# A change to a kernel

A Trainium2 kernel in raw Bass. Each change is traced through the code before it is run; then its result is given, and at the end why.

## The inputs

From the reference program:

~~~python
D_MODEL = 1024
BATCH = 1
SEQ = 256
DEPTH = 2
D_FF = 2816
N_EVEN = (DEPTH + 1) // 2
N_ODD = DEPTH // 2
N_ADA = 9
EPS = 1e-6
NEG_INF = -1e30
Q_BLOCK = 128
CONV_WIDTH = 512
CONV_GROUPS = 8
CONV_TAPS = 3
MLA_HEADS = 8
MLA_NOPE = 64
MLA_ROPE = 32
MLA_V = 64
Q_LORA = 256
KV_LORA = 128
ROPE_THETA = 10000.0
HY_IN = 3 * CONV_WIDTH + Q_LORA + KV_LORA + MLA_ROPE
HY_MIX = CONV_WIDTH + MLA_HEADS * MLA_V
NSA_HEADS = 16
NSA_KV_HEADS = 2
NSA_GROUP = NSA_HEADS // NSA_KV_HEADS
NSA_DK = 64
CMP_BLOCK = 32
CMP_STRIDE = 16
CMP_HID = 128
SLC_BLOCK = 64
N_SEL = 8
WINDOW = 512
FORCE_SCORE = 1e4
NSA_KV_W = 2 * NSA_KV_HEADS * NSA_DK
NSA_IN = NSA_HEADS * NSA_DK + 3 * NSA_KV_W + 3 * NSA_HEADS
N_MIXERS = 2
CONV_WIDTH_2 = 31
N_HEADS = 8
HEAD_DIM = 64
QK_WIDTH = N_HEADS * 2 * HEAD_DIM
V_WIDTH = N_HEADS * 2 * HEAD_DIM
RMS_EPS = 1e-6
SUBLN_EPS = 1e-5
LN_EPS = 1e-5
N_CONV_LAYERS = (DEPTH + 1) // 2
N_ATTN_LAYERS = DEPTH // 2
_drawn_inputs = setup_inputs
def setup_inputs(seed=0):
    out = dict(first_inputs(seed))
    for name, value in second_inputs(seed + 1).items():
        if name != "x":
            out[name + "_2"] = value
    return out
def setup_inputs(seed=0):
    import zlib
    import numpy as np
    out = dict(_drawn_inputs(seed))
    spreads = {}
    factors = {'norm_g': 3.615,
     'hy_q_norm': 8.0,
     'hy_kv_norm': 8.0,
     'nsa_cmp_pe': 21.264,
     'nsa_gate_b': 23.262,
     'attn_lambda_q1_2': 6.694,
     'attn_lambda_q2_2': 3.944,
     'conv_b_pw1_2': 2.667,
     'conv_ln_b_2': 2.809}
    for name, (base, spread) in spreads.items():
        noise = np.random.default_rng([zlib.crc32(name.encode()), seed]).standard_normal(out[name].shape)
        drawn = base * np.exp(spread * noise) if base else spread * noise
        out[name] = __import__('jax').numpy.asarray(drawn.astype(out[name].dtype))
    for name, factor in factors.items():
        out[name] = (out[name] * factor).astype(out[name].dtype)
    return out
~~~

## The kernel

This version passes the check below. Parts that the changes do not touch are left out, as marked.

~~~python
import math
from contextlib import ExitStack
import numpy as np
import concourse.bass as bass
from concourse import mybir
F32 = mybir.dt.float32
F32R = mybir.dt.float32r
BF16 = mybir.dt.bfloat16
I32 = mybir.dt.int32
ALU = mybir.AluOpType
ACT = mybir.ActivationFunctionType
AXX = mybir.AxisListType.X
P = 128
T = 256
TT = T // P
D = 1024
KD = D // P
# ... lines 18 to 21 left out
EPS = 1e-6
# ... lines 23 to 46 left out
NCMP = (T - 32) // 16 + 1
# ... lines 48 to 62 left out
class Count(dict):
    def take(self, name, n=1):
        v = self.get(name, 0)
        self[name] = v + n
        return v
def program(nc, x_in, pos_in, vec_in, con_in, ada_in, stream_in, out):
    ctx = ExitStack()
    with ctx:
        def sb(name, shape, dt=F32):
            return ctx.enter_context(nc.sbuf_tensor(name, shape, dt))
        def ps(name, shape):
            return ctx.enter_context(nc.psum_tensor(name, shape, F32))
        def sem(name):
            return ctx.enter_context(nc.semaphore(name))
# ... lines 77 to 82 left out
        hf = sb("hf", [P, KD, T])
# ... lines 84 to 87 left out
        g_hi = sb("g_hi", [P, 2 * T], F32R)
        g_lo = sb("g_lo", [P, 2 * T], F32R)
        z_hi = sb("z_hi", [P, 2 * T], F32R)
        z_lo = sb("z_lo", [P, 2 * T], F32R)
        rstd = sb("rstd", [P, T])
# ... lines 93 to 100 left out
        ones = {n: sb(f"ones{n}", [P, P]) for n in (1024, 256, 128)}
# ... lines 102 to 124 left out
        AB = ps("AB", [P, 2, 512])
        M = ps("M", [P, 512])
        N = ps("N", [P, 512])
        x_loaded = sem("x_loaded")
        vec_loaded = sem("vec_loaded")
        con_loaded = sem("con_loaded")
        pos_loaded = sem("pos_loaded")
        raw_in = [sem(f"raw_in{s}") for s in range(3)]
        hi_done = [sem(f"hi_done{s}") for s in range(3)]
        lo_done = [sem(f"lo_done{s}") for s in range(3)]
        used = [sem(f"used{s}") for s in range(3)]
        ada_in_ = [sem(f"ada_in{s}") for s in range(2)]
        ada_mac = sem("ada_mac")
        ada_cols = sem("ada_cols")
        ada_mod = sem("ada_mod")
        act_ready = sem("act_ready")
# ... lines 141 to 146 stand in the diff
        u_ready = sem("u_ready")
        hh_ready = sem("hh_ready")
        h_ready = sem("h_ready")
        silu_done = sem("silu_done")
        gf_done = sem("gf_done")
        ghi_done = sem("ghi_done")
        glo_done = sem("glo_done")
        dve_link = sem("dve_link")
        act_link = sem("act_link")
        stored = sem("stored")
        rope_in = sem("rope_in")
        rope_ready = sem("rope_ready")
        res_ready = sem("res_ready")
        read_act = sem("read_act")
        read_dve = sem("read_dve")
        u_copied = sem("u_copied")
# ... lines 163 to 199 left out
        block = ctx.enter_context(nc.Block())
        plan = [("begin",)]
        for n in range(6):
            layer, j = divmod(n, 3)
            plan.append(("norm", n))
            plan.append([("ffn", 2 * layer + j // 2), ("hybrid",) if layer == 0 else ("nsa",)][j == 1])
            plan.append(("add", n))
        plan.append(("final",))
        for n in range(6):
            layer, j = divmod(n, 3)
            plan.append(("norm", 6 + n))
            plan.append([("ffn", 4 + 2 * layer + j // 2), ("conformer",) if layer == 0 else ("diff",)][j == 1])
            plan.append(("add", 6 + n))
        plan.append(("end",))
        NSLAB = sum({"ffn": 3 * NSTEP, "hybrid": 14, "nsa": 16, "conformer": 12, "diff": 16}.get(kind, 0)
                    for kind, *_ in plan)
# ... lines 216 to 221 left out
        def out_bank(bt):
            return M if bt % 2 == 0 else N
# ... lines 224 to 229 left out
        def mla_groups():
            gs = []
            for t in range(TT):
                for h in range(0, 8, 2):
                    nk = (t + 1) * P
                    gs.append(dict(
                        units=[(qT[0:96, h + u, t * P:(t + 1) * P], kT[0:96, h + u, 0:nk],
                                [(t * P, ident_b[:, :], causal_b[:, :])]) for u in range(2)],
                        nk=nk, room=T, tiles=t + 1, batch=t, scale=1.0, sums=h,
# ... lines 239 to 265 left out
                                               [(t * P, ident_b[:, :], causal_b[:, :])]))
                                at = (branch - 1) * P + g * 64
                                gs.append(dict(units=us, nk=nk, room=T, tiles=t + 1, batch=bt, sums=h,
                                               pv=[((h + u) * 64, [vt[:, j, at:at + 64] for j in range(t + 1)])
                                                   for u in range(2)]))
                        bt += 1
            return gs
        def diff_groups():
            gs = []
            for t in range(TT):
                for h in range(8):
                    gs.append(dict(
                        units=[(qT[:, h, t * P:(t + 1) * P], kz[:, h, m, :],
                                [(0, slope_b[:, h, :], dist_b[:, t, :])]) for m in range(2)],
                        nk=T, room=T, tiles=TT, batch=t * 4 + h // 2, sums=(h % 2) * 2,
                        pv=[(((h % 2) * 2 + m) * P, [vt[:, j, h * P:(h + 1) * P] for j in range(TT)])
                            for m in range(2)]))
# ... lines 283 to 288 stand in the diff
            def load(slot, slab, n):
                if not isinstance(n, int) or n:
                    sp.wait_ge(lo_done[slot], n)
                sp.dma_start(raw[slot][:, :], stream_in[bass.ds(slab, 1), :, :].rearrange("a p n -> (a p) n")
                             ).then_inc(raw_in[slot], 16)
            def next_slab():
                j = c.take("slab")
                load(j % 3, j, j // 3)
            def load_ada(buf, q, done):
                if done is not None:
                    sp.wait_ge(ada_mac, done)
                sp.dma_start(ada_raw[:, buf, :], ada_in[bass.ds(q, 1), :, :].rearrange("a p n -> (a p) n")
                             ).then_inc(ada_in_[buf], 16)
            def begin():
                sp.dma_start(vec[:, :], vec_in).then_inc(vec_loaded, 16)
                load_ada(0, 0, None)
                sp.dma_start(x[:, :, :], x_in).then_inc(x_loaded, 16)
                load_ada(1, 1, None)
                sp.dma_start(hf[:, :, :].rearrange("p k t -> p (k t)")[:, 0:NCON], con_in).then_inc(con_loaded, 16)
# ... lines 308 to 310 left out
            def ffn(f):
# ... lines 312 to 316 left out
                j0 = c.take("slab", 3 * NSTEP - 2)
                ring = step_slots(j0)
                def step(i, ada):
                    for r, (slot, n) in enumerate(ring):
                        load(slot, i * 3 + (j0 - 3 + r), i + n)
# ... lines 322 to 335 left out
                c["slab"] -= 1
                next_slab()
            def mixer(n):
                for _ in range(n):
                    next_slab()
            def hybrid():
# ... lines 342 to 351 left out
            steps = {"begin": begin, "ffn": ffn, "hybrid": hybrid, "nsa": lambda: mixer(16),
                     "conformer": lambda: mixer(12), "diff": lambda: mixer(16), "end": end,
                     "add": lambda n: c.take("x_new", KD), "final": lambda: c.take("x_new", KD)}
            for kind, *a in plan:
                if kind in steps:
                    steps[kind](*a)
        @block.tensor
        def _(pe):
            c = Count()
            def slab():
                j = c.take("slab")
                pe.wait_ge(lo_done[j % 3], j // 3 + 1)
                return hi[j % 3], lo[j % 3], used[j % 3]
            def cols(q):
                pe.wait_ge(ada_mac, q * KD + KD)
                for j in range(PAIR):
                    mm = nc.tensor.matmul(M[:, j:j + 1], ada_acc[:, j * P:(j + 1) * P], one[:, 0:1],
                                          start=True, stop=True)
                mm.then_inc(ada_cols, 1)
            def begin():
# ... lines 372 to 383 stand in the diff
                for t in range(TT):
# ... lines 385 to 394 stand in the diff
            def up(first, ab, slot):
                for cc in range(2):
                    for k in range(KD):
                        if first and cc == 0:
                            wait_h(k)
                        at = k * 2 * P + cc * P
# ... lines 401 to 413 stand in the diff
                g0 = c.take("g", NSTEP)
                for ab in range(2):
                    j = c.take("slab")
                    pe.wait_ge(lo_done[j % 3], j // 3 + 1)
                    up(ab == 0, ab, j % 3)
                for b in range(4):
                    nc.tensor.matmul(Y[:, 2 * b:2 * b + 2, :].rearrange("p k t -> p (k t)"), zero_b[:, 0:P],
                                     zero_b[:, :], start=True, stop=False, skip_group_check=True)
                ring = step_slots(c.take("slab", 3 * NSTEP - 3))
                def steps(lo_i, hi_i, ada):
                    with pe.Fori(lo_i, hi_i) as i:
                        if ada:
                            cols(i + (q0 - 1))
                        pe.wait_ge(lo_done[ring[0][0]], i + (ring[0][1] + 1))
                        pe.wait_ge(gf_done, i + g0)
                        up(False, 0, ring[0][0])
                        pe.wait_ge(lo_done[ring[1][0]], i + (ring[1][1] + 1))
                        up(False, 1, ring[1][0])
                        pe.wait_ge(lo_done[ring[2][0]], i + (ring[2][1] + 1))
                        pe.wait_ge(glo_done, i + g0)
                        down(ring[2][0])
                if n_ada in (0, NSTEP):
                    steps(1, NSTEP, n_ada > 0)
                else:
                    steps(1, n_ada + 1, True)
                    steps(n_ada + 1, NSTEP, False)
                if n_ada == NSTEP:
                    cols(q0 + NSTEP - 1)
# ... lines 442 to 453 stand in the diff
                o = c.take("res")
                old = c.setdefault("hist", [])
                if o >= 2:
                    for s_, n_ in old[o - 2]:
                        pe.wait_ge(s_, n_)
                old.append([r if isinstance(r, tuple) else (READERS[r], c.take("read_" + r) + 1) for r in readers])
                return AB[:, o % 2, :]
            def halves(bank):
                return [bank[:, 0:T], bank[:, T:2 * T]]
            def all_read():
                pe.wait_ge(read_act, c["read_a"])
                pe.wait_ge(read_dve, c["read_d"])
            def features(outs, first=False):
                w_hi, w_lo, done = slab()
                for cc in range(2):
                    for k in range(KD):
# ... lines 470 to 472 left out
                        mm = mm3(outs[cc], w_hi[:, at:at + P], w_lo[:, at:at + P], h_hi[:, k, :], h_lo[:, k, :],
                                 k == 0, k == KD - 1)
                return mm.then_inc(done, 1)
            def tokens(outs, n):
                w_hi, w_lo, done = slab()
                for t in range(TT):
                    for k in range(KD):
                        mm = mm3(outs[t], h_hi[:, k, t * P:(t + 1) * P], h_lo[:, k, t * P:(t + 1) * P],
                                 w_hi[:, k * 2 * P:k * 2 * P + n], w_lo[:, k * 2 * P:k * 2 * P + n],
                                 k == 0, k == KD - 1)
                return mm.then_inc(done, 1)
# ... lines 484 to 487 left out
            def turn(n_chunks):
                for m in range(n_chunks // 2):
                    bank = result((h_ready, c["h"] + KD - n_chunks + 2 * m + 2))
                    for cc in range(2):
                        for t in range(TT):
                            at = (2 * m + cc) * P
                            mm = nc.tensor.transpose(bank[:, cc * T + t * P:cc * T + (t + 1) * P],
                                                     ot[:, t, at:at + P], ident[:, :])
                    mm.then_inc(turned, 1)
            def attention(groups, beside=None):
                g0 = c.take("grp", len(groups))
                b0 = c.take("batch", groups[-1]["batch"] + 1)
                def scores(g):
# ... lines 501 to 503 left out
                    for u, (q_ap, k_ap, bias) in enumerate(gr["units"]):
                        out_ = score_bank(G)[:, u * gr["room"]:u * gr["room"] + gr["nk"]]
                        nc.tensor.matmul(out_, q_ap, k_ap, start=True, stop=not bias)
                        for i, (b_at, l_ap, r_ap) in enumerate(bias):
                            mm = nc.tensor.matmul(out_[:, b_at:b_at + r_ap.shape[-1]], l_ap, r_ap, start=False,
                                                  stop=(i == len(bias) - 1))
                    mm.then_inc(s_ready, 1)
                def transposes(g):
# ... lines 512 to 516 left out
                    for u in range(len(gr["units"])):
                        for t in range(gr["tiles"]):
                            at = u * gr["room"] + t * P
                            mm = nc.tensor.transpose(turn_bank(G)[:, n * P:(n + 1) * P], pr[:, G % 3, at:at + P],
                                                     ident[:, :])
                            n += 1
                    mm.then_inc(t_ready, 1)
                def values(g):
# ... lines 525 to 530 left out
                    for out_at, vs in gr["pv"]:
                        out_ = out_bank(bt)[:, out_at:out_at + vs[0].shape[-1]]
                        for t, v_ap in enumerate(vs):
                            rows_ = v_ap.shape[0]
                            mm = nc.tensor.matmul(out_, pT[0:rows_, G % 2, n * P:(n + 1) * P], v_ap, start=(t == 0),
                                                  stop=(t == len(vs) - 1))
                            n += 1
                    mm.then_inc(pv_done, 1)
# ... lines 539 to 547 left out
            def hybrid():
# ... lines 549 to 552 left out
                stat(2, ones[256])
                pe.wait_ge(lat_u, 1)
                stat(1, ones[128], 2)
# ... lines 556 to 559 left out
                w_hi, w_lo, done = slab()
                pe.wait_ge(lat_ready, 2)
                for h in range(0, 8, 2):
                    outs = halves(result("a", "d"))
                    for cc in range(2):
                        for r in range(2):
                            at = r * D + (h + cc) * P
                            mm = mm3(outs[cc], w_hi[:, at:at + P], w_lo[:, at:at + P], g_hi[:, r * T:(r + 1) * T],
                                     g_lo[:, r * T:(r + 1) * T], r == 0, r == 1)
                    mm.then_inc(res_ready if h < 6 else done, 1)
                w_hi, w_lo, done = slab()
                for h in range(0, 8, 2):
                    outs = halves(result("a"))
                    for cc in range(2):
                        at = (h + cc) * P
                        mm = mm3(outs[cc], w_hi[:, at:at + P], w_lo[:, at:at + P], z_hi[:, 0:T], z_lo[:, 0:T],
                                 True, True)
                    mm.then_inc(res_ready, 1)
                for t in range(TT):
                    bank = result("d")
                    vh, vl = (s_[:, 0:8 * P].rearrange("p (h n) -> p h n", h=8)[:, :, 64:128] for s_ in (w_hi, w_lo))
                    mm = mm3(bank, z_hi[:, t * P:(t + 1) * P], z_lo[:, t * P:(t + 1) * P], vh, vl, True, True)
                    mm.then_inc(res_ready if t == 0 else done, 1)
# ... lines 583 to 589 left out
            def nsa():
# ... lines 591 to 599 left out
                for kv in range(2):
                    w_hi, w_lo, done = slab()
                    pe.wait_ge(cmp_in, 3)
                    bank = result("h")
                    th, tl = ((g_hi, g_lo), (z_hi, z_lo))[kv]
                    for n, (r_hi, r_lo) in enumerate((
# ... lines 606 to 608 left out
                        for j in range(16):
# ... lines 610 to 615 left out
                            mm = mm3(out_, w_hi[:, j * P:(j + 1) * P], w_lo[:, j * P:(j + 1) * P], a, b_,
                                     j == 0, j == 15)
                    mm.then_inc(done, 1)
                pe.wait_ge(hid_ready, 2)
                bank = result("a")
                nc.tensor.matmul(bank[:, 0:2 * NCMP], v("cmp_w2k", 0, 128), hid[:, 0, :], start=True, stop=True
                                 ).then_inc(res_ready, 1)
                bank = result("a")
                for g in range(2):
                    mm = nc.tensor.matmul(bank[0:NCMP, g * 64:(g + 1) * 64],
                                          hid[:, 1, :].rearrange("p (n g) -> p g n", g=2)[:, g, :],
                                          v("cmp_w2v", 0, 64), start=True, stop=True)
                mm.then_inc(res_ready, 1)
                all_read()
                attention(nsa_groups())
                pe.wait_ge(o_read, c["batch"])
                turn(8)
                out_product()
            def conformer():
                for j in range(8):
                    features(halves(result("c")), first=(j == 0))
                for k in range(KD):
# ... lines 638 to 644 stand in the diff
                    features(halves(result("a")), first=(j == 0))
                for j in range(8, 12):
                    tokens(halves(result("a")), 2 * P)
                pe.wait_ge(lam_in, 1)
                bank = result("e")
                nc.tensor.matmul(bank[:, 0:2], ones[128][:, :], small[:, 4:6], start=True, stop=True
                                 ).then_inc(res_ready, 1)
                all_read()
                attention(diff_groups())
                pe.wait_ge(ot_ready, TT)
                turn(8)
                out_product()
            steps = {"begin": begin, "norm": norm, "ffn": ffn, "add": add, "final": final, "hybrid": hybrid, "nsa": nsa,
                     "conformer": conformer, "diff": diff}
# ... lines 659 to 664 stand in the diff
            def link(ins):
                act_n = c.take("link") + 1
                ins.then_inc(act_link, 1)
                act.wait_ge(act_link, act_n)
            def split(slot, n):
                if not isinstance(n, int) or n:
                    act.wait_ge(used[slot], n)
                act.wait_ge(raw_in[slot], n * 16 + 16)
                nc.scalar.activation(hi[slot][:, :], raw[slot][:, :], ACT.Copy).then_inc(hi_done[slot], 1)
            def next_slab():
                if c.get("ahead", 0):
                    c["ahead"] -= 1
                else:
                    j = c.take("slab")
                    split(j % 3, j // 3)
            def ahead():
                n = min(2, NSLAB - c["slab"])
                for _ in range(n):
                    next_slab()
                c["ahead"] = n
            def begin():
# ... lines 686 to 688 left out
                nc.scalar.activation(sin_, qT[:, 1, :], ACT.Sin, scale=small[:, 3:4])
                nc.scalar.activation(cos_, qT[:, 3, :], ACT.Sin).then_inc(rope_ready, 1)
            def norm(n):
                s0 = c.take("sq", KD)
                u0 = c.take("u", KD)
                c.take("hh", KD)
                for k in range(KD):
# ... lines 696 to 701 left out
                    nc.scalar.activation(hf[:, k, :], x[:, k, :], ACT.Square).then_inc(sq_ready, 1)
                for k in range(KD):
                    act.wait_ge(u_ready, u0 + k + 1)
                    if n < 6:
                        nc.scalar.activation(h_hi[:, k, :], hf[:, k, :], ACT.Identity,
                                             bias=modv(n // 3, 3 * (n % 3), k)).then_inc(hh_ready, 1)
                    else:
                        nc.scalar.activation(h_hi[:, k, :], hf[:, k, :], ACT.Copy).then_inc(hh_ready, 1)
            def g_split(g, to=g_hi):
                act.wait_ge(gf_done, g + 1)
                nc.scalar.activation(to[:, :], gf[:, :], ACT.Copy).then_inc(ghi_done, 1)
            def ffn(f):
# ... lines 714 to 716 left out
                j0 = c.take("slab", 3 * NSTEP - 3)
                ring = step_slots(j0)
                b_ = (j0 - 1) % 3, (j0 - 1) // 3
                def step(i):
                    (sa, na), (sb_, nb), (sw, nw) = ring
                    split(sa, i + na)
                    act.wait_ge(used[b_[0]], i + b_[1])
                    nc.scalar.activation(silu[:, :], AB[:, A, :], ACT.Silu).then_inc(silu_done, 1)
                    split(sb_, i + nb)
                    split(sw, i + nw)
                    g_split(i + (g0 - 1))
                first = 1
                if j0 < 3:
                    step(1)
                    first = 2
                with act.Fori(first, NSTEP) as i:
                    step(i)
                j = c["slab"] - 2
                act.wait_ge(used[j % 3], j // 3 + 1)
                nc.scalar.activation(silu[:, :], AB[:, A, :], ACT.Silu).then_inc(silu_done, 1)
                next_slab()
                g_split(g0 + NSTEP - 1, z_hi)
                ahead()
            def add(n):
# ... lines 741 to 749 stand in the diff
                s0 = c.take("sq", KD)
                for k in range(KD):
                    act.wait_ge(x_new, c["x_new"] - KD + k + 1)
                    nc.scalar.activation(hf[:, k, :], x[:, k, :], ACT.Square).then_inc(sq_ready, 1)
                c.take("x_new", KD)
            def start_mixer():
                c["base"] = c["slab"] - c["ahead"]
            def ready(j):
                j += c["base"]
                act.wait_ge(used[j % 3], j // 3 + 1)
            def passing(n=1):
                act.wait_ge(res_ready, c.take("passing", n) + n)
            def halves(bank):
                return [bank[:, 0:T], bank[:, T:2 * T]]
            def bank():
                return AB[:, c.take("res") % 2, :]
# ... lines 766 to 788 left out
            def turn(n_chunks, gain_=None, first=0):
                for m in range(n_chunks // 2):
                    bk = bank()
                    act.wait_ge(turned, c.take("turned") + 1)
                    for cc in range(2):
                        k = first + 2 * m + cc
                        scale = 1.0 if gain_ is None else gain_
                        nc.scalar.activation(h_hi[:, k, :], halves(bk)[cc], ACT.Copy, scale=scale
                                             ).then_inc(hh_ready, 1)
            def hybrid():
# ... lines 799 to 802 left out
                for n, (to, k1) in enumerate(((0, 2), (2, 1))):
# ... lines 804 to 807 left out
                    for k in range(k1):
                        nc.scalar.activation(hf[:, to + k, :], vt[:, n, k * T:(k + 1) * T], ACT.Square
                                             ).then_inc(sq_ready, 1)
                    if n == 0:
                        next_slab()
                c.take("sq", 3)
                next_slab()
                for k in range(2):
                    act.wait_ge(lat_u, k + 1)
                    nc.scalar.activation(g_hi[:, k * T:(k + 1) * T], gf[:, k * T:(k + 1) * T], ACT.Copy
                                         ).then_inc(lat_hi, 1)
                act.wait_ge(lat_u, 3)
                nc.scalar.activation(z_hi[:, 0:T], hf[:, 3, :], ACT.Copy).then_inc(lat_hi, 1)
# ... lines 821 to 841 left out
                def w_out(slot):
# ... lines 843 to 848 left out
                for k in range(4):
                    nc.scalar.activation(h_hi[:, k, :], hf[:, 4 + k, :], ACT.Copy).then_inc(hh_ready, 1)
                turn(4, first=4)
                next_slab()
                ahead()
            def nsa():
# ... lines 855 to 857 left out
                for j in range(4):
                    ready(j)
                    read(nc.scalar.activation(qT[:, 2 * j:2 * j + 2, :].rearrange("p k t -> p (k t)"), bank(), ACT.Copy,
                                         scale=0.125))
                    next_slab()
                for kv in range(2):
                    ready(4 + kv)
                    bk = bank()
                    th = (g_hi, z_hi)[kv]
# ... lines 867 to 902 left out
                ahead()
            def conformer():
# ... lines 905 to 914 left out
                s0 = c.take("sq", KD)
                for k in range(KD):
                    act.wait_ge(cen_ready, k + 1)
                    nc.scalar.activation(hf[:, k, :], qT[:, k, :], ACT.Square).then_inc(sq_ready, 1)
                operand()
                for k in range(KD + 1):
                    if k < KD:
                        act.wait_ge(ln_u, k + 1)
                        nc.scalar.activation(kT[:, k, :], hf[:, k, :], ACT.Silu, bias=v("ln_b", k)).then_inc(ln_silu, 1)
# ... lines 924 to 927 left out
                ahead()
            def diff():
# ... lines 930 to 932 left out
                for j in range(4):
                    ready(j)
                    read(nc.scalar.activation(qT[:, 2 * j:2 * j + 2, :].rearrange("p k t -> p (k t)"), bank(), ACT.Copy,
                                         scale=0.125))
# ... lines 937 to 951 left out
                nc.scalar.activation(small[:, 6:8], bank()[:, 0:2], ACT.Exp, scale=float(P)).then_inc(lam_exp, 1)
# ... lines 953 to 956 left out
                ahead()
            steps = {"begin": begin, "norm": norm, "ffn": ffn, "add": add, "final": final, "hybrid": hybrid, "nsa": nsa,
                     "conformer": conformer, "diff": diff}
            for kind, *a in plan:
                if kind in steps:
                    steps[kind](*a)
        @block.vector
        def _(dve):
            c = Count()
            def link(ins):
                n = c.take("link") + 1
                ins.then_inc(dve_link, 1)
                dve.wait_ge(dve_link, n)
            def split(slot, n):
                dve.wait_ge(hi_done[slot], n + 1)
                nc.vector.tensor_tensor(lo[slot][:, :], raw[slot][:, :], hi[slot][:, :].bitcast(F32),
                                        ALU.subtract).then_inc(lo_done[slot], 1)
            def next_slab():
                if c.get("ahead", 0):
                    c["ahead"] -= 1
                else:
                    j = c.take("slab")
                    split(j % 3, j // 3)
            def ahead():
                n = min(2, NSLAB - c["slab"])
                for _ in range(n):
                    next_slab()
                c["ahead"] = n
            def mac(buf, q, n):
# ... lines 986 to 988 left out
                for k in range(1, KD):
                    dve.wait_ge(ada_mac, q * KD + k)
                    nc.vector.scalar_tensor_tensor(ada_acc[:, :], w[:, k, :], cact[:, k:k + 1], ada_acc[:, :],
                                                   ALU.mult, ALU.add).then_inc(ada_mac, 1)
            def mod_out(q):
# ... lines 994 to 996 left out
                nc.vector.tensor_tensor(mod[:, bass.ds(at, PAIR)], M[:, 0:PAIR], b, ALU.add).then_inc(ada_mod, 1)
            def begin():
                nc.vector.memset(one[:, :], 1.0)
                for n, t in ones.items():
# ... lines 1001 to 1005 left out
                for q in range(4):
                    mac(q % 2, q, q // 2)
                    mod_out(q)
                    if q == 0:
                        dve.wait_ge(con_loaded, 16)
                        con = hf[:, :, :].rearrange("p k t -> p (k t)")
# ... lines 1012 to 1025 left out
            def rope_angles():
# ... lines 1027 to 1034 left out
                link(nc.vector.tensor_scalar(ang, ang, small[:, 2:3], None, ALU.mult))
                link(nc.vector.tensor_scalar(turns, ang, 1 / (2 * pi), big, ALU.mult, ALU.add))
                link(nc.vector.tensor_scalar(turns, turns, -big, None, ALU.add))
                link(nc.vector.scalar_tensor_tensor(ang, turns, -c1, ang, ALU.mult, ALU.add))
                link(nc.vector.scalar_tensor_tensor(ang, turns, -c2, ang, ALU.mult, ALU.add))
                top = float(np.nextafter(np.float32(pi), np.float32(0)))
                link(nc.vector.tensor_scalar(ang, ang, top, -top, ALU.min, ALU.max))
                link(nc.vector.scalar_tensor_tensor(cos_in, ang, -1.0, ang, ALU.mult, ALU.max))
                nc.vector.tensor_scalar(cos_in, cos_in, -1.0, pi / 2, ALU.mult, ALU.add).then_inc(rope_in, 1)
            def rsqrt(y, value, t, done=None):
                link(nc.vector.tensor_scalar(y.bitcast(I32), value.bitcast(I32), -0.5, float(0x5f3759df),
                                             ALU.mult, ALU.add))
                for step in range(3):
                    link(nc.vector.tensor_tensor(t, value, y, ALU.mult))
                    link(nc.vector.scalar_tensor_tensor(t, t, -0.5, y, ALU.mult, ALU.mult))
                    last = nc.vector.scalar_tensor_tensor(y, t, 1.5, y, ALU.add, ALU.mult)
                    if step == 2 and done is not None:
# ... lines 1052 to 1058 stand in the diff
                dve.wait_ge(dve_link, c.take("link", 2) + 2)
                rsqrt(root[:, :], var[:, 0:TT], var[:, TT:2 * TT], root_ready if scale is None else None)
# ... lines 1061 to 1067 stand in the diff
                    dve.wait_ge(ada_mod, c["mod"])
                    link(nc.vector.scalar_tensor_tensor(gain[:, :], modv(l, 3 * j + 1, 0, KD), 1.0,
                                                        v("norm_g", n * KD, KD), ALU.add, ALU.mult))
                    g = gain[:, :]
# ... lines 1072 to 1084 stand in the diff
                        dve.wait_ge(hh_ready, hh0 + k)
                        if n < 6:
                            ins = nc.vector.scalar_tensor_tensor(
                                h_lo[:, j, :], hf[:, j, :], modv(n // 3, 3 * (n % 3), j),
                                h_hi[:, j, :].bitcast(F32), ALU.add, ALU.subtract)
                        else:
                            ins = nc.vector.tensor_tensor(h_lo[:, j, :], hf[:, j, :], h_hi[:, j, :].bitcast(F32),
                                                          ALU.subtract)
                        ins.then_inc(h_ready, 1)
            def gate_mul(g, last_gf=True):
                dve.wait_ge(silu_done, g + 1)
                if last_gf:
                    dve.wait_ge(glo_done, g)
                nc.vector.tensor_tensor(gf[:, :], silu[:, :], AB[:, B, :], ALU.mult).then_inc(gf_done, 1)
            def gate_lo(g, to_hi=g_hi, to_lo=g_lo):
                dve.wait_ge(ghi_done, g + 1)
                nc.vector.tensor_tensor(to_lo[:, :], gf[:, :], to_hi[:, :].bitcast(F32), ALU.subtract
                                        ).then_inc(glo_done, 1)
            def ffn(f):
# ... lines 1104 to 1108 left out
                ring = step_slots(c.take("slab", 3 * NSTEP - 3))
# ... lines 1110 to 1129 left out
                gate_mul(g0 + NSTEP - 1)
                next_slab()
                gate_lo(g0 + NSTEP - 1, z_hi, z_lo)
                ahead()
                if n_ada == NSTEP:
                    mod_out(q0 + NSTEP - 1)
                if n_ada:
                    c["mod"] = q0 + n_ada
            def add(n):
                c.take("x_new", KD)
                half = 0.5 if n % 3 != 1 else 1.0
                if n < 6:
                    dve.wait_ge(ada_mod, c["mod"])
                    g_src = modv(n // 3, 3 * (n % 3) + 2, 0, KD)
                else:
                    l, j = divmod(n - 6, 3)
# ... lines 1146 to 1154 stand in the diff
                rstd_of(EPS)
                for k in range(KD + 1):
                    if k < KD:
                        bias = v("b_pw2", k) if n == 7 else 0.0
                        ins = nc.vector.scalar_tensor_tensor(hf[:, k, :], Y[:, k, :], bias, rstd[:, :],
                                                             ALU.add, ALU.mult)
                        ins.then_inc(dve_link, 1)
                        c.take("link")
                    if k:
                        dve.wait_ge(dve_link, c["link"] - (1 if k < KD else 0))
                        nc.vector.scalar_tensor_tensor(x[:, k - 1, :], hf[:, k - 1, :], gate[:, k - 1:k],
                                                       x[:, k - 1, :], ALU.mult, ALU.add).then_inc(x_new, 1)
            def final():
                c.take("x_new", KD)
                rstd_of(EPS)
                for k in range(KD):
                    nc.vector.scalar_tensor_tensor(x[:, k, :], x[:, k, :], v("final_g", k), rstd[:, :],
                                                   ALU.mult, ALU.mult).then_inc(x_new, 1)
            def start_mixer():
                c["base"] = c["slab"] - c["ahead"]
            def ready(j):
                j += c["base"]
                dve.wait_ge(used[j % 3], j // 3 + 1)
# ... lines 1178 to 1213 left out
            def turn(n_chunks, gain_=None, first=0):
                for m in range(n_chunks // 2):
                    bk = bank()
                    dve.wait_ge(hh_ready, c["hh"] - KD + first + 2 * m + 2)
                    for cc in range(2):
                        k = first + 2 * m + cc
                        if gain_ is None:
# ... lines 1221 to 1226 left out
            def hybrid():
# ... lines 1228 to 1233 left out
                rstd_of(EPS, scale=float(96 ** -0.5))
                for k in range(2):
                    nc.vector.scalar_tensor_tensor(gf[:, k * T:(k + 1) * T], vt[:, 0, k * T:(k + 1) * T],
                                                   v("q_norm", k), rstd[:, :], ALU.mult, ALU.mult).then_inc(lat_u, 1)
                dve.wait_ge(lat_hi, 2)
                nc.vector.tensor_tensor(g_lo[:, :], gf[:, :], g_hi[:, :].bitcast(F32), ALU.subtract
                                        ).then_inc(lat_ready, 1)
                rstd_of(EPS)
                nc.vector.scalar_tensor_tensor(hf[:, 3, :], vt[:, 1, 0:T], v("kv_norm"), rstd[:, :], ALU.mult,
# ... lines 1243 to 1246 left out
                link(nc.vector.tensor_tensor(hf[64:96, 1, :], kr[64:96, :], cos_[64:96, :], ALU.mult))
                link(nc.vector.tensor_tensor(hf[64:96, 1, :], hf[64:96, 1, :], gf[64:96, 0:T], ALU.add))
                nc.vector.tensor_copy(kT[64:96, :, :], hf[64:96, 1, :].unsqueeze(1).to_broadcast([32, 8, T]))
                dve.wait_ge(lat_hi, 3)
                nc.vector.tensor_tensor(z_lo[:, 0:T], hf[:, 3, :], z_hi[:, 0:T].bitcast(F32), ALU.subtract
                                        ).then_inc(lat_ready, 1)
                next_slab()
                def conv(n):
# ... lines 1255 to 1258 left out
                    y = hf[:, 4 + n, :]
                    link(nc.vector.tensor_scalar(y, cu[:, n, 0:T], v("hy_conv", n), None, ALU.mult))
                    for tap in (1, 2):
                        link(nc.vector.scalar_tensor_tensor(y, cu[:, n, tap:tap + T], v("hy_conv", tap * 4 + n), y,
                                                            ALU.mult, ALU.add))
# ... lines 1264 to 1272 left out
                for h in range(0, 8, 2):
# ... lines 1274 to 1280 left out
                    link(nc.vector.tensor_tensor(qT[64:96, h:h + 2, :], qT[64:96, h:h + 2, :], g3, ALU.add))
# ... lines 1282 to 1295 left out
                def gate_b(m, j):
                    def run():
                        ready(j)
                        y = hf[:, 4 + 2 * m:6 + 2 * m, :].rearrange("p k t -> p (k t)")
# ... lines 1300 to 1302 left out
                def last():
                    next_slab()
                attention(mla_groups(), batch, {0: lambda: conv(3), 1: gate_b(0, 8), 2: gate_b(1, 9), 3: last})
                hh0 = c.take("hh", KD)
                c.take("h", KD)
                for k in range(4):
                    dve.wait_ge(hh_ready, hh0 + k + 1)
                    nc.vector.tensor_tensor(h_lo[:, k, :], hf[:, 4 + k, :], h_hi[:, k, :].bitcast(F32), ALU.subtract
# ... lines 1311 to 1313 left out
                ahead()
            def nsa():
# ... lines 1316 to 1322 left out
                for kv in range(2):
                    bk = bank()
                    th, tl = ((g_hi, g_lo), (z_hi, z_lo))[kv]
# ... lines 1326 to 1340 left out
                nc.vector.tensor_tensor(gates[:, :, :], bank()[:, 0:96].rearrange("p (a b) -> p a b", a=TT),
                                        v("gate_b", 0, 48).unsqueeze(1).to_broadcast([P, TT, 48]), ALU.add
# ... lines 1343 to 1352 left out
                def batch(b_, bt):
# ... lines 1354 to 1367 left out
                    if branch:
                        link(ins)
                        ins = nc.vector.tensor_tensor(o, o, gf[:, :], ALU.add)
# ... lines 1371 to 1377 left out
                ahead()
            def conformer():
# ... lines 1380 to 1384 left out
                def taps(j):
                    for tap in range(31):
                        for k in (j, j + 1):
                            src = upad[:, k, tap:tap + T]
                            n = c.take("link") if tap < 30 else c["link"]
                            if tap == 0:
                                ins = nc.vector.tensor_scalar(qT[:, k, :], src, v("w_dw", k), v("b_dw", k), ALU.mult,
                                                              ALU.add)
                            else:
                                dve.wait_ge(dve_link, n - 1 if tap < 30 else c["link"] - 1 + (k - j))
                                ins = nc.vector.scalar_tensor_tensor(qT[:, k, :], src, v("w_dw", tap * KD + k),
                                                                     qT[:, k, :], ALU.mult, ALU.add)
                            ins.then_inc(dve_link if tap < 30 else dw_done, 1)
                for j in range(8):
                    dve.wait_ge(u_copied, c.take("cu") + 1)
                    nc.vector.scalar_tensor_tensor(upad[:, j, 15:15 + T], bank()[:, 0:T], v("b_pw1", j),
                                                   silu[:, (j % 2) * T:(j % 2 + 1) * T], ALU.add, ALU.mult
# ... lines 1402 to 1408 left out
                link(nc.vector.tensor_copy(mu, N[:, 0:T]))
                for k in range(KD):
                    nc.vector.tensor_tensor(qT[:, k, :], qT[:, k, :], mu, ALU.subtract).then_inc(cen_ready, 1)
                rstd_of(1e-5)
                hh0 = c.take("hh", KD)
                c.take("h", KD)
                for k in range(KD):
                    nc.vector.scalar_tensor_tensor(hf[:, k, :], qT[:, k, :], v("ln_g", k), rstd[:, :], ALU.mult,
# ... lines 1417 to 1422 left out
                ahead()
            def diff():
# ... lines 1425 to 1434 left out
                link(nc.vector.tensor_scalar(small[:, 204:205], small[:, 7:8], small[:, 6:7], -LAMBDA_INIT,
                                             ALU.subtract, ALU.add))
                def batch(b_, bt):
# ... lines 1438 to 1443 left out
                    nc.vector.tensor_tensor(ot[:, t, hp * 2 * P:(hp + 1) * 2 * P].rearrange("p (h n) -> p h n", h=2),
                                            g4[:, 0:4:2, :], g4[:, 1:4:2, :], ALU.add).then_inc(o_read, 1)
                    dve.wait_ge(o_read, bt + 1)
                attention(diff_groups(), batch)
                for t in range(TT):
                    sq = hf[:, 4 * t:4 * t + 4, :].rearrange("p k t -> p (k t)")
                    o = ot[:, t, :]
                    link(nc.vector.tensor_tensor(sq, o, o, ALU.mult))
                    link(nc.vector.tensor_reduce(rec[:, 0:8], sq.rearrange("p (h n) -> p h n", h=8), AXX, ALU.add))
                    link(nc.vector.tensor_scalar(var[:, 0:8], rec[:, 0:8], 1.0 / P, 1e-5, ALU.mult, ALU.add))
# ... lines 1454 to 1461 left out
                ahead()
            c["mod"] = 4
            steps = {"begin": begin, "norm": norm, "ffn": ffn, "add": add, "final": final, "hybrid": hybrid, "nsa": nsa,
                     "conformer": conformer, "diff": diff}
            for kind, *a in plan:
                if kind in steps:
                    steps[kind](*a)
# ... lines 1469 to 1536 left out
def vectors(i):
# ... lines 1538 to 1552 left out
    for name, (_, n) in VEC.items():
# ... lines 1554 to 1566 left out
def kernel(**inputs):
# ... lines 1568 to 1571 left out
    args = [nc.dram_tensor(name, a.shape, mybir.dt.from_np(a.dtype), kind="ExternalInput").ap()
            for name, a in arrays.items()]
    out = nc.dram_tensor("out_t", (P, KD, T), F32, kind="ExternalOutput").ap()
# ... lines 1575 to 1577 left out
~~~

## The check

Each version is built for the chip and then run in the instruction-level simulator with its race detector on. The run must end, and the outputs must be finite and agree with the reference within bounds. A version can fail by a data race, a semaphore race, a deadlock, NaN or inf, wrong values, a read of memory that it has not written, or a refusal by the build. The simulator fills memory that was never written with NaN and refuses most reads of bytes that still belong to an earlier tile.

## Change 1, to the kernel above

~~~diff
--- before.py
+++ after.py
@@ -141,6 +141,8 @@
         const_ready = sem("const_ready")
         x_new = sem("x_new")
         sq_ready = sem("sq_ready")
+        pair_ready = sem("pair_ready")
+        y_ready = sem("y_ready")
         stat_ready = sem("stat_ready")
         root_ready = sem("root_ready")
         rstd_ready = sem("rstd_ready")
@@ -283,6 +285,15 @@
             return gs
         def step_slots(j):
             return [((j + r) % 3, (j + r) // 3 - 1) for r in range(3)]
+        def result_bank(eng, c, n, b):
+            last = c["slab"] - c["ahead"] - 1
+            if n % 3 == 1:
+                j = last - 3 + b
+                eng.wait_ge(used[j % 3], j // 3 + 1)
+            elif b < 3:
+                eng.wait_ge(y_ready, 3 * (n // 3 * 2 + n % 3 // 2) + b + 1)
+            else:
+                eng.wait_ge(used[last % 3], last // 3 + 1)
         @block.sync
         def _(sp):
             c = Count()
@@ -372,12 +383,12 @@
                 pe.wait_ge(const_ready, 1)
                 for q in range(4):
                     cols(q)
-            def stat(n_chunks, ones_, base=0):
-                s0 = c.take("sq", n_chunks)
+            def stat(n_chunks, ones_, base=0, done=sq_ready, every=1):
+                s0 = c.take("pair" if done is pair_ready else "sq", n_chunks)
                 for k in range(n_chunks):
-                    pe.wait_ge(sq_ready, s0 + k + 1)
+                    pe.wait_ge(done, s0 + k + 1)
                     for t in range(TT):
-                        mm = nc.tensor.matmul((M, N)[t][:, 0:1], hf[:, base + k, t * P:(t + 1) * P], ones_[:, 0:1],
+                        mm = nc.tensor.matmul((M, N)[t][:, 0:1], hf[:, base + every * k, t * P:(t + 1) * P], ones_[:, 0:1],
                                               start=(k == 0), stop=(k == n_chunks - 1))
                 mm.then_inc(stat_ready, 1)
                 pe.wait_ge(root_ready, c.take("stat") + 1)
@@ -385,10 +396,13 @@
                     mm = nc.tensor.matmul(N[:, t * P:(t + 1) * P], root[:, t:t + 1].to_broadcast([P, P]),
                                           ident[:, :], start=True, stop=True)
                 mm.then_inc(rstd_ready, 1)
+            def stat_pairs():
+                c.take("sq", KD)
+                stat(KD // 2, ones[1024], done=pair_ready, every=2)
             def norm(n):
                 if n == 0:
                     pe.wait_ge(ada_mod, 4)
-                stat(KD, ones[1024])
+                stat_pairs()
                 c.take("h", KD)
             def wait_h(k):
                 pe.wait_ge(h_ready, c["h"] - KD + k + 1)
@@ -401,13 +415,15 @@
                         mm = mm3(AB[:, ab, cc * T:(cc + 1) * T], hi[slot][:, at:at + P], lo[slot][:, at:at + P],
                                  h_hi[:, k, :], h_lo[:, k, :], k == 0, k == KD - 1)
                 mm.then_inc(used[slot], 1)
-            def down(slot, t_hi=g_hi, t_lo=g_lo):
+            def down(slot, t_hi=g_hi, t_lo=g_lo, last=False):
                 for n in range(KD):
                     for cc in range(2):
                         at = cc * D + n * P
                         mm = mm3(Y[:, n, :], hi[slot][:, at:at + P], lo[slot][:, at:at + P],
                                  t_hi[:, cc * T:(cc + 1) * T], t_lo[:, cc * T:(cc + 1) * T], False, False,
                                  skip_group_check=True)
+                    if last and n % 2 and n < KD - 1:
+                        mm.then_inc(y_ready, 1)
                 mm.then_inc(used[slot], 1)
             def ffn(f):
                 q0, n_ada = ADA_FFN.get(f, (0, 0))
@@ -442,12 +458,12 @@
                 j = c.take("slab")
                 pe.wait_ge(lo_done[j % 3], j // 3 + 1)
                 pe.wait_ge(glo_done, g0 + NSTEP)
-                down(j % 3, z_hi, z_lo)
+                down(j % 3, z_hi, z_lo, last=True)
             def add(n):
                 if n >= 6:
-                    stat(KD, ones[1024])
+                    stat_pairs()
             def final():
-                stat(KD, ones[1024])
+                stat_pairs()
             READERS = {"a": read_act, "d": read_dve, "c": cu_done, "y": yc_done, "h": hid_ready, "m": cmp_in,
                        "g": gate_in, "e": lam_exp}
             def result(*readers):
@@ -638,7 +654,7 @@
                     pe.wait_ge(dw_done, k + 1)
                     mm = nc.tensor.matmul(N[:, 0:T], ones[1024][:, :], qT[:, k, :], start=(k == 0), stop=(k == KD - 1))
                 mm.then_inc(mean_ready, 1)
-                stat(KD, ones[1024])
+                stat_pairs()
                 out_product()
             def diff():
                 for j in range(8):
@@ -659,6 +675,20 @@
             for kind, *a in plan:
                 if kind in steps:
                     steps[kind](*a)
+        @block.gpsimd
+        def _(pool):
+            c = Count()
+            def pairs():
+                s0 = c.take("sq", KD)
+                for k in range(0, KD, 2):
+                    pool.wait_ge(sq_ready, s0 + k + 2)
+                    nc.gpsimd.tensor_tensor(hf[:, k, :], hf[:, k, :], hf[:, k + 1, :], ALU.add
+                                            ).then_inc(pair_ready, 1)
+            for kind, *a in plan:
+                if kind in ("norm", "final", "conformer") or kind == "add" and a[0] >= 6:
+                    pairs()
+                elif kind == "hybrid":
+                    c.take("sq", 3)
         @block.scalar
         def _(act):
             c = Count()
@@ -741,9 +771,9 @@
                 c.take("x_new", KD)
                 if n >= 6:
                     s0 = c.take("sq", KD)
-                    j = c["slab"] - c["ahead"] - 1
-                    act.wait_ge(used[j % 3], j // 3 + 1)
                     for k in range(KD):
+                        if k % 2 == 0:
+                            result_bank(act, c, n, k // 2)
                         bias = v("b_pw2", k) if n == 7 else 0.0
                         nc.scalar.activation(hf[:, k, :], Y[:, k, :], ACT.Square, bias=bias).then_inc(sq_ready, 1)
             def final():
@@ -1052,7 +1082,7 @@
                         last.then_inc(done, 1)
                     else:
                         link(last)
-            def rstd_of(eps, scale=None):
+            def rstd_of(eps, scale=None, copy=True):
                 dve.wait_ge(stat_ready, c.take("stat") + 1)
                 for t, bank_ in enumerate((M, N)):
                     nc.vector.tensor_scalar(var[:, t:t + 1], bank_[:, 0:1], eps, None, ALU.add).then_inc(dve_link, 1)
@@ -1061,7 +1091,8 @@
                 if scale is not None:
                     nc.vector.tensor_scalar(root[:, :], root[:, :], scale, None, ALU.mult).then_inc(root_ready, 1)
                 dve.wait_ge(rstd_ready, c["stat"])
-                link(nc.vector.tensor_copy(rstd[:, :], N[:, 0:T]))
+                if copy:
+                    link(nc.vector.tensor_copy(rstd[:, :], N[:, 0:T]))
             def norm(n):
                 if n < 6:
                     l, j = divmod(n, 3)
@@ -1072,13 +1103,13 @@
                 else:
                     l, j = divmod(n - 6, 3)
                     g = v("mix_pre", l * KD, KD) if j == 1 else v("ffn_pre", (2 * l + j // 2) * KD, KD)
-                rstd_of(EPS)
+                rstd_of(EPS, copy=False)
                 u0 = c.take("u", KD)
                 hh0 = c.take("hh", KD)
                 c.take("h", KD)
                 for k in range(KD + 1):
                     if k < KD:
-                        nc.vector.scalar_tensor_tensor(hf[:, k, :], x[:, k, :], g[:, k:k + 1], rstd[:, :],
+                        nc.vector.scalar_tensor_tensor(hf[:, k, :], x[:, k, :], g[:, k:k + 1], N[:, 0:T],
                                                        ALU.mult, ALU.mult).then_inc(u_ready, 1)
                     if k:
                         j = k - 1
@@ -1146,9 +1177,9 @@
                     g_src = v("mix_post", l * KD, KD) if j == 1 else v("ffn_post", (2 * l + j // 2) * KD, KD)
                 link(nc.vector.tensor_scalar(gate[:, :], g_src, half, None, ALU.mult))
                 if n < 6:
-                    j = c["slab"] - c["ahead"] - 1
-                    dve.wait_ge(used[j % 3], j // 3 + 1)
                     for k in range(KD):
+                        if k % 2 == 0:
+                            result_bank(dve, c, n, k // 2)
                         nc.vector.scalar_tensor_tensor(x[:, k, :], Y[:, k, :], gate[:, k:k + 1], x[:, k, :],
                                                        ALU.mult, ALU.add).then_inc(x_new, 1)
                     return
~~~

### Trace

1. Hunks in order.
 - Semaphores `pair_ready` and `y_ready` are added.
 - `result_bank(eng, c, n, b)` waits per Y bank, on `used[...]` for mixers and on `y_ready` for ffn banks 0 to 2.
 - `stat` gains `done` and `every`. It reads `hf[:, base + every * k]` and writes column 0 of M and N.
 - `stat_pairs` takes 8 of "sq" and runs 4 chunks on `pair_ready`. It is used in norm, add (n >= 6), final and conformer.
 - `down(..., last)` increments `y_ready` after n = 1, 3, 5.
 - A gpsimd block adds `hf[:, k+1]` into `hf[:, k]` for even k.
 - ScalarE and VectorE `add` replace one whole-Y wait by four bank waits.
 - `rstd_of(copy=False)` in VectorE `norm` skips the copy, and `N[:, 0:T]` becomes the third tensor operand.

2. Counts of `sq_ready`. ScalarE increments 8 times in norm, 8 in add for n >= 6, 8 in final, 8 in conformer and 3 in hybrid (k1 = 2, then 1). GpSimd takes 8 for `"norm", "final", "conformer"` and for add with `a[0] >= 6`, and takes 3 for hybrid.
 - Norm 0: s0 = 0, waits 2, 4, 6, 8.
 - Norm 1: s0 = 8, waits 10 to 16. Hybrid then moves the count to 19, so norm 2 waits 21, 23, 25, 27.
 - TensorE keeps "sq" in step through `c.take("sq", KD)`. Its hybrid `stat(2, ...)` therefore starts at s0 = 16 and waits 17 and 18, then the one-chunk stat waits 19.
 The three streams agree.

3. Counts of `pair_ready`. GpSimd gives 4 per phase. TensorE does `c.take("pair" if done is pair_ready else "sq", n_chunks)` with 4, so it waits 1..4, then 5..8. Chunks read are 0, 2, 4, 6. Flags are start at k = 0 and stop at k = 3. Each chunk holds the sum of two squares and `ones[1024]` is unchanged, so the mean covers all eight chunks. The value is preserved up to rounding.

4. Is the GpSimd add legal and ordered? Operands are `hf` slices in SBUF, fp32, [128, 256], with no PSUM. Output and first input are the same bytes, element for element. The Trainium skill's GPSIMD page warns that consecutive Pool instructions are no barrier between cores. Here the instruction for k = 0 touches chunks 0 and 1, and k = 2 touches 2 and 3, so none reads what its neighbour wrote. ScalarE meanwhile may write chunk k+2, which is disjoint. The wait for s0 + k + 2 covers both inputs.

5. Who overwrites `hf` after GpSimd? In norm, VectorE writes `hf[:, k, :]` only after `stat_ready` and `rstd_ready`. The matmul raising `stat_ready` follows the fourth `pair_ready` wait, so every GpSimd read and write has completed. In add for n >= 6, VectorE's `hf` write also follows `rstd_of(EPS)`. Conformer's write follows `rstd_of(1e-5)`. The odd chunks, read by GpSimd alone, are covered by the same chain. ScalarE's next squares follow `x_new`, which is later still. Closed.

6. `y_ready` values. The condition `last and n % 2 and n < KD - 1` is true at n = 1, 3, 5, giving three increments per ffn, on a different instruction from the `used[slot]` increment at n = 7. The index `n // 3 * 2 + n % 3 // 2` gives 0, 1, 2, 3 for n = 0, 2, 3, 5, then 4, 5, 6, 7 for n = 6, 8, 9, 11, matching the ffn numbers in `plan`. Add 0 waits 1, 2, 3; add 2 waits 4, 5, 6; add 11 waits 22, 23, 24. TensorE reaches 24 in total. Only TensorE increments it, and matmuls complete in program order per the TensorE page, so value 3f + b + 1 means bank b of ffn f.

7. Can a bank be read while TensorE still writes it? `Y[:, 2 * b:2 * b + 2, :]` is 2 * 256 * 4 = 2048 bytes, one bank, as the zeroing matmuls also use it. After n = 1, `down` writes only chunks 2 to 7, which are banks 1 to 3. Bank 3 waits for `used[last]`, raised after n = 7. The PSUM page allows different banks at once. Closed for ffn.

8. Mixers: `j = last - 3 + b`. Conformer has 12 slabs: eight features, then four for the output product. With relative last = 11, b = 0..3 name slabs 8, 9, 10, 11. Diff and nsa have 16: 12..15. Hybrid has 14: 10..13, consistent with `gate_b(0, 8)` and `gate_b(1, 9)` using 8 and 9. The `used` threshold j // 3 + 1 is the number every other reader of that slab uses. Slabs last-3 and last share a semaphore; last waits for one more. The body of `out_product` is left out, so its chunk order is not shown; four slabs with two chunks per slab fill eight chunks.

9. Does the earlier start disturb `hf` or x? In add 7, ScalarE may write `hf[:, 0, :]` while TensorE runs the last output slab. Could VectorE still be reading `hf` for `h_lo`? `used[last-3]` rises only after `features` contracts k = 0..7 for that slab, which needs all h chunks, so every `h_lo` write, and any `hf` read it makes, is complete. TensorE reads no `hf` in the output product. In ffn, `hf` was consumed before `up` finished. For n < 6, VectorE writes x early, and TensorE does not read x. The next norm's ScalarE squares land in `hf` under the same argument. New M/N writes come from `stat`, behind the product in TensorE order.

10. Is M safe from the last ada column? `mod_out(q0 + NSTEP - 1)` precedes `add` on VectorE. The next `stat` needs `pair_ready`, then `sq_ready`, then `x_new`, which follows it. Closed for n < 6. The `ADA_FFN` table is left out, but the modulation columns serve only n < 6.

11. `N[:, 0:T]` as operand in norm. Inputs are x (SBUF), N (PSUM) and pointer g (SBUF): one PSUM tensor, which the PSUM page allows. TensorE wrote both 128-column halves before `rstd_ready`. Who writes N next? Within ffn, `cols` writes M, `up` writes AB, `down` writes Y. The mixers start on AB and reach N only after a first product that needs all eight h chunks. `h_ready` for the last chunk comes from VectorE after the k = 7 read of N, and engine updates fire at completion in a FIFO engine. No bank meeting is found.

12. Removed link after the copy: did it guard anything else? `gain` has its own `link`. Root is ordered through `root_ready` and `rstd_ready`. The x writes are ordered through `x_new`, `sq_ready`, `pair_ready`, `stat_ready`. With no copy there is no `take("link")` either, so counts stay level. `rstd` is refilled by copying calls in hybrid, add, final and conformer before their reads.

13. Deadlock? GpSimd waits on ScalarE only; TensorE waits on GpSimd; after norm 0, the ScalarE squares that GpSimd adds wait on `x_new`, on centred data or on Y banks that TensorE finishes without waiting for `add`. `ahead()` runs before `add`, as before. No cycle.

14. Weighing: the riskiest accesses are the early `hf` writes during an output product and the direct read of N. The first closes on `used[j % 3]` for slab last-3, which implies all of h; the second on `h_ready`. The left-out `out_product` is the main residue. The forecast is a pass.

Verdict before the run: it passes the check (chance of passing: 88 in 100).

### Result

The version passed the check.

## Why change 1 passed

A near version failed with a data race:

~~~text
RaceCondition: Single-core race (core 0)
READ(hf) without proper synchronization with prior op WRITE(hf) which is Activation instruction #95, but this READ is only synchronized with Activation instructions through #94.
Prior Instruction I-8158 : ACT Activation wait:S[read_act]>=1 out=[dt.float32@hf_set:[[2048, 128], [1, 256]]] in=[dt.float32@vt_set:[[2048, 128], [1, 256]], 0, 1, 0] func=ActivationFunctionType.Square  update:S[sq_ready]++1
[cut]
~~~

From that version to this one:

~~~diff
--- before.py
+++ after.py
@@ -398,4 +398,5 @@
                 mm.then_inc(rstd_ready, 1)
             def stat_pairs():
+                c.take("sq", KD)
                 stat(KD // 2, ones[1024], done=pair_ready, every=2)
             def norm(n):
~~~

The easiest place to break was the `sq_ready` count on TensorE. `stat_pairs` waits on `pair_ready`, and `stat` then advances only "pair". ScalarE still adds 8 to `sq_ready` in each norm. The line `c.take("sq", KD)` keeps TensorE's own count level. After norms 0 and 1 it stands at 16, so hybrid's `stat(2, ones[256])` waits for 17 and 18, and the one-chunk stat for 19. GpSimd counts separately and takes 3 for hybrid.

The near version lacks only that line. Its hybrid stat would start at 0 and wait for 1 and 2, values passed in norm 0, so the waits order nothing. The message fits: the prior write is a `Square` from `vt` into `hf`, waiting on `read_act`, with `update:S[sq_ready]++1`, which is hybrid's statistic. The reading instruction is not named; it is likely the TensorE matmul in that `stat`.

The deciding rule comes from the code: a semaphore wait must name a value that is not reached before the intended increment, so a stream that takes its wait values from a local count must advance that count by every earlier increment. The message confirms the missing ordering. The Trainium skill describes the engines as unsynchronized apart from semaphores, so the near fault would be real on a chip (not run there).

The trace in hindsight. Step 2 decided it: it gave TensorE's s0 = 16 and the waits 17, 18 and 19, and named `c.take("sq", KD)` as what keeps the streams level. The last step ranked other accesses as riskiest.
Step 5 is false in "ScalarE's next squares follow `x_new`": in `add` for n >= 6 they follow `result_bank`, in conformer `cen_ready`, and in hybrid the message shows `read_act`. Step 9 gives the ordering for `add`.
Steps 8 and 9 rested on `out_product`, left out, and step 11 on left-out mixer lines. The pass settles for the simulator that its detector met no race there.

To carry over. When a consumer is moved from one semaphore to another, check that its local count of the old semaphore still advances by every increment, because a later wait on it, here hybrid's statistic, otherwise passes on a stale value.
